# A change to a kernel

A Trainium2 kernel in Tile for eight cores. Each change is traced through the code before it is run; then its result is given, and at the end why.

## The inputs

From the reference program:

~~~python
D_MODEL = 1024
BATCH = 1
SEQ = 1024
DEPTH = 1
GRID_W = 64
CTX_LEN = 256
N_HEADS = 8
N_KV_HEADS = 2
HEAD_DIM = 128
Q_GROUP = N_HEADS // N_KV_HEADS
ATTN_WIDTH = N_HEADS * HEAD_DIM
KV_WIDTH = N_KV_HEADS * HEAD_DIM
ROPE_AXIS_DIM = HEAD_DIM // 2
ROPE_THETA = 10000.0
Q_BLOCK = 128
D_HYENA = D_MODEL // 2
HYENA_ORDER = 2
FILTER_EMB_DIM = 33
FILTER_HIDDEN = 64
FILTER_INNER = 2
DECAY_TARGET = 1e-2
FAST_DECAY_PCT = 0.3
SLOW_DECAY_PCT = 1.5
N_BRANCHES = 2
D_FF = 2816
CONV_W = 3
RMS_EPS = 1e-6
PROJ_WIDTH = ATTN_WIDTH + 2 * KV_WIDTH + (HYENA_ORDER + 1) * D_HYENA + N_BRANCHES * D_MODEL
N_MOD = 6
kernel_name = 'hybrid_gqa_hyena_convffn_prefix_dit'
_first_inputs = setup_float32
~~~

The reference program's inputs, by name, type and shape, before any split over the cores:

~~~text
x: bfloat16 [1, 1024, 1024]
c: bfloat16 [1, 1024]
ctx: bfloat16 [1, 256, 1024]
c_ctx: bfloat16 [1024]
w_mod: bfloat16 [1, 1024, 6144]
b_mod: bfloat16 [1, 6144]
norm1_w: bfloat16 [1, 1024]
norm2_w: bfloat16 [1, 1024]
w_in: bfloat16 [1, 1024, 5120]
b_in: bfloat16 [1, 5120]
q_norm_w: bfloat16 [1, 128]
k_norm_w: bfloat16 [1, 128]
hy_conv_w: bfloat16 [1, 3, 1536]
hy_conv_b: bfloat16 [1, 1536]
filt_w1: bfloat16 [1, 33, 64]
filt_b1: bfloat16 [1, 64]
filt_w_inner: bfloat16 [1, 2, 64, 64]
filt_b_inner: bfloat16 [1, 2, 64]
filt_freq: bfloat16 [1, 64]
filt_w_out: bfloat16 [1, 64, 2048]
hy_skip: bfloat16 [1, 2, 512]
w_attn_out: bfloat16 [1, 1024, 1024]
w_hy_out: bfloat16 [1, 512, 1024]
w_o: bfloat16 [1, 1024, 1024]
b_o: bfloat16 [1, 1024]
w_up: bfloat16 [1, 1024, 5632]
b_up: bfloat16 [1, 5632]
ffn_conv_w: bfloat16 [1, 3, 5632]
ffn_conv_b: bfloat16 [1, 5632]
w_down: bfloat16 [1, 2816, 1024]
b_down: bfloat16 [1, 1024]
final_norm_w: bfloat16 [1024]
~~~

## The kernel

This version passes the check below. Parts that the changes do not touch are left out, as marked.

~~~python
import math
from contextlib import ExitStack
import numpy as np
import ml_dtypes
import concourse.bass as bass
from concourse import mybir
from concourse.kernels.custom_comms.operand import DstId, remote_transfer
from concourse.libnrt import PhysicalAddress, get_dma_mask_from_physical, logical_to_physical_core_id
from concourse.kernels.custom_comms.mesh import tile_mesh_allgather_device, tile_mesh_alltoall_device
AF = mybir.ActivationFunctionType
OP = mybir.AluOpType
AX = mybir.AxisListType
BF = mybir.dt.bfloat16
F32 = mybir.dt.float32
ET = mybir.EngineType
G8 = [list(range(8))]
# ... lines 17 to 65 left out
def kernel(tc, ins, outs):
    nc = tc.nc
    V, S, T, P = nc.vector, nc.scalar, nc.tensor, nc.gpsimd
# ... lines 69 to 72 left out
    sb = es.enter_context(tc.sbuf_pool(name="sb", bufs=1))
# ... lines 74 to 80 left out
    ld = nc.sync.dma_start
# ... lines 82 to 90 left out
    es.enter_context(tc.manual_schedule(engines={ET.PE, ET.Activation, ET.DVE, ET.Pool, ET.SP}))
# ... lines 92 to 95 left out
    mhalf = sb.tile([128, 8], F32, name="mhalf")
    V.memset(mhalf[:], -0.5)
    warm = sb.tile([128, 1], F32, name="warm")
    crow = sb.tile([2, 128], BF, name="crow")
    ld(out=crow[0:1], in_=ins["c"][0:1, :])
    P.dma_start(out=crow[1:2], in_=ins["c_ctx"][:].unsqueeze(0))
# ... lines 102 to 111 left out
    P.dma_start(out=fw1b[0:33, 0], in_=ins["filt_w1"][0])
    P.dma_start(out=fw1b[:, 1:3], in_=ins["filt_w_inner"][0].rearrange("j a b -> a j b"))
    P.dma_start(out=prh[0:1, 0:64], in_=ins["filt_freq"][0:1])
    P.dma_start(out=prh[1:2, 0:64], in_=ins["filt_b1"][0:1])
    P.dma_start(out=prh[2:4, 0:64], in_=ins["filt_b_inner"][0])
    zT = mid.tile([33, 1024], F32, name="zT", tag="h8")
    P.dma_start(out=zT[:], in_=K["z"][:])
    S.activation(out=warm[:], in_=mhalf[:, 0:1], func=AF.Tanh)
    xb = sb.tile([128, 1024], BF, name="xb")
    ld(out=xb[:], in_=ins["x"][0])
    cxb = mid.tile([32, 1024], BF, name="cxb", tag="b2", bufs=4)
    ld(out=cxb[:], in_=ins["ctx"][0])
    prow = sb.tile([64, 128], BF, name="prow")
    ld(out=prow[0:8], in_=ins["norm1_w"][0].rearrange("(k p) -> k p", p=128))
    ld(out=prow[8:16], in_=ins["norm2_w"][0].rearrange("(k p) -> k p", p=128))
    ld(out=prow[16:64], in_=ins["b_mod"][0].rearrange("(k p) -> k p", p=128))
    wkv = sb.tile([128, 8, 512], BF, name="wkv", tag="W10")
    for k in range(0, 8, 2):
        ld(out=wkv[:, k:k + 2], in_=ins["w_in"][0, 128 * k:128 * k + 256, 1024:1536].rearrange("(k p) c -> p k c", p=128))
    rope = mid.tile([128, 2, 128], F32, name="rope", tag="rope")
    ld(out=rope[:], in_=K["rope"][bass.ds(pid * 128, 128)])
    wn = mid.tile([128, 2, 128], BF, name="wn")
    ld(out=wn[:, 1], in_=ins["k_norm_w"][0:1].to_broadcast([128, 128]))
    ld(out=wn[:, 0], in_=ins["q_norm_w"][0:1].to_broadcast([128, 128]))
    brow = sb.tile([10, 512], BF, name="brow")
    ld(out=brow[0:10], in_=ins["b_in"][0].rearrange("(r c) -> r c", c=512))
    wq = sb.tile([128, 8, 1024], BF, name="wq", tag="B16")
# ... lines 139 to 150 left out
    sc_ = "j (s c) -> j s c"
    ld(out=prl[0:1].rearrange(sc_, s=2), in_=bin_h[0:2, ch].unsqueeze(0))
    ld(out=prl[2:5].rearrange(sc_, s=2), in_=cw_h[:, 0:2, ch])
    ld(out=prl[8:9].rearrange(sc_, s=2), in_=cb_h[0:2, ch].unsqueeze(0))
    ld(out=prl[1:2, 0:64], in_=bin_h[2:3, ch])
    ld(out=prl[5:8, 0:64], in_=cw_h[:, 2, ch])
    ld(out=prl[9:10, 0:64], in_=cb_h[2:3, ch])
    wout = mid.tile([64, 4, 64], BF, name="wout")
    ld(out=wout[:], in_=ins["filt_w_out"][0].rearrange("a (q c) -> a q c", q=4)[:, :, ch])
    dec = mid.tile([128, 8, 2, 64], BF, name="dec", tag="dec")
    ld(out=dec[:], in_=K["dec"][bass.ds(pid, 1)].rearrange("o p a b c -> (o p) a b c"))
    rot = mid.tile([128, 4, 2, 4], F32, name="rot")
    ld(out=rot[:], in_=K["rot"][:])
    skip = mid.tile([128, 2, 64], BF, name="skip")
    for o in range(2):
        ld(out=skip[:, o], in_=ins["hy_skip"][0, o:o + 1, ch].to_broadcast([128, 64]))
# ... lines 167 to 172 left out
        ld(out=wmod2[:, 512 * j:512 * j + 512], in_=ins["w_mod"][0, :, 2048 + 512 * j:2560 + 512 * j])
# ... lines 174 to 180 left out
    ld(out=perm[:], in_=K["perm"][bass.ds(pid, 1)].rearrange("o p a b -> (o p) a b"))
# ... lines 182 to 184 left out
    ld(out=frow[0:6], in_=ins["ffn_conv_w"][0].rearrange("j (a c) -> (j a) c", a=2)[:, fsl])
    ld(out=frow[6:8], in_=ins["ffn_conv_b"][0].rearrange("(a c) -> a c", a=2)[:, fsl])
    ld(out=frow[8:10], in_=ins["b_up"][0].rearrange("(a c) -> a c", a=2)[:, fsl])
    def bias_mm(dst, r, n, start, idt=ident, kr=10):
        T.matmul(dst, idt[0:kr, r:r + 1].to_broadcast([kr, n]), brow[0:kr, :], start=start, stop=not start)
    def rstd(dst, ss, n, inv):
        p = ss.shape[0]
        V.tensor_scalar(out=dst, in0=ss, scalar1=inv, scalar2=1e-6, op0=OP.mult, op1=OP.add)
        P.tensor_tensor(out=dst, in0=dst, in1=mhalf[0:p, 0:n], op=OP.pow)
    hp = []
    for g in range(2):
        hp.append(mid.tile([128, 1026], F32, name=f"hp{g}", tag=f"hp{g}"))
        P.memset(hp[g][:, 0:1], 0.0)
        P.memset(hp[g][:, 1025:1026], 0.0)
# ... lines 199 to 205 left out
    S.activation(out=cth[:, 0:2], in_=cps[:, 0:2], func=AF.Tanh, scale=0.5)
    S.activation(out=warm[:], in_=mhalf[:, 0:1], func=AF.Sin)
    V.tensor_scalar(out=cth[:, 2:4], in0=cth[:, 0:2], scalar1=0.5, scalar2=0.5, op0=OP.mult, op1=OP.add)
    cT = sb.tile([128, 2], BF, name="cT")
    V.tensor_tensor(out=cT[:], in0=cps[:, 0:2], in1=cth[:, 2:4], op=OP.mult)
# ... lines 211 to 216 left out
    V.tensor_copy(out=msb[:], in_=mps[:, 0:32])
# ... lines 218 to 221 left out
        V.tensor_copy(out=fw1[0:33, 0], in_=fw1b[0:33, 0])
        V.tensor_copy(out=fw1[:, 1:3], in_=fw1b[:, 1:3])
        php = mmt("php", BF, [128, 1024])
        T.transpose(php[:, 0:4], prh, ident[0:4, 0:4])
        V.tensor_copy(out=hcol[:, 0:4], in_=php[:, 0:4])
        V.tensor_scalar(out=fsc[:, 0:1], in0=hcol[0:64, 0:1], scalar1=1.0 / (2 * math.pi), scalar2=None, op0=OP.mult)
        V.tensor_tensor(out=fsc[:, 1:4], in0=hcol[0:64, 1:4], in1=fsc[:, 0:1].to_broadcast([64, 3]), op=OP.mult)
# ... lines 229 to 233 left out
    def mlp_mm(l):
        kk = 33 if l == 0 else 64
        cur = mlp["x"]
        mlp["ps"] = [mmt(f"fps{l}{n}") for n in range(2)]
        for n in range(2):
            T.matmul(mlp["ps"][n][0:64, :], fw1[0:kk, l], cur[0:kk, 512 * n:512 * n + 512], start=True, stop=True)
    def mlp_act(l):
        mlp["y"] = [mid.tile([64, 512], F32, name=f"fy{l}{n}", tag="fy", bufs=2) for n in range(2)]
        for n in range(2):
            S.activation(out=mlp["y"][n][:], in_=mlp["ps"][n][0:64, :], func=AF.Identity, scale=fsc[:, 0:1], bias=fsc[:, 1 + l:2 + l])
    def mlp_red(l, n):
        y = mlp["y"][n]
        y2 = mid.tile([64, 512], F32, name=f"fz{l}{n}", tag="fz", bufs=1)
        V.tensor_scalar(out=y2[:], in0=y[:], scalar1=MAGIC, scalar2=MAGIC, op0=OP.add, op1=OP.subtract)
        V.tensor_tensor(out=y[:], in0=y[:], in1=y2[:], op=OP.subtract)
    def mlp_sin(l, n):
# ... lines 250 to 252 left out
        dst = nxt[0:64, 512 * n:512 * n + 512] if l < 2 else hid[:, 514 * n:514 * n + 512]
        S.activation(out=dst, in_=mlp["y"][n][:], func=AF.Sin, scale=6.283185)
# ... lines 255 to 258 left out
    st = sb.tile([128, 8], F32, name="st")
# ... lines 260 to 262 left out
    with tc.collective(replica_groups=G8, shared_outs=[mall[:]], sems=1) as cc:
        cc.remote_dma_broadcast_einops(mall[:], msb[:], remote_sem=cc.sems[0], repeat="R p f -> S p R f")
        S.activation(out=xn[:], in_=xb[:], func=AF.Square, accum_out=st[:, 0:1])
        S.activation(out=cxn[:], in_=cxb[:], func=AF.Square, accum_out=st[0:32, 1:2])
        rstd(st[:, 2:3], st[:, 0:1], 1, 1.0 / 1024)
        rstd(st[0:32, 3:4], st[0:32, 1:2], 1, 1.0 / 1024)
        pcp = mmt("pcp", BF, [128, 1024])
        T.transpose(pcp[:, 0:64], prow[:], ident[0:64, 0:64])
        V.tensor_copy(out=col[:], in_=pcp[:, 0:64])
        V.tensor_scalar(out=xn[:], in0=xb[:], scalar1=st[:, 2:3], scalar2=None, op0=OP.mult)
        V.tensor_scalar(out=cxn[:], in0=cxb[:], scalar1=st[0:32, 3:4], scalar2=None, op0=OP.mult)
# ... lines 274 to 281 left out
        cc.wait_inc(cc.sems[0], 16, acquire=[mall[:]])
# ... lines 283 to 286 left out
    V.reduce_sum(out=mv[:].rearrange("p j k b -> p (j k b)"), in_=mall[:].rearrange("p r f -> p f r"), axis=AX.X)
    V.tensor_tensor(out=mvf, in0=mvf, in1=col[:, 16:32].unsqueeze(2).to_broadcast([128, 16, 2]), op=OP.add)
    A1 = sb.tile([128, 8, 2], F32, name="A1")
    V.scalar_tensor_tensor(out=A1[:], in0=mv[:, 1], scalar=1.0, in1=col[:, 0:8].unsqueeze(2).to_broadcast([128, 8, 2]), op0=OP.add, op1=OP.mult)
    for k in range(4):
        S.activation(out=hTx[1][:, k, :], in_=xtp[1][:, k, :], func=AF.Identity, scale=A1[:, 4 + k, 0:1], bias=mv[:, 0, 4 + k, 0:1])
        V.tensor_scalar(out=hTx[0][:, k, :], in0=xtp[0][:, k, :], scalar1=A1[:, k, 0:1], scalar2=mv[:, 0, k, 0:1], op0=OP.mult, op1=OP.add)
    htmp = mid.tile([128, 8, 32], F32, name="htmp", tag="fz", bufs=1)
    V.tensor_tensor(out=htmp[:], in0=ctp[:, :, 0:32], in1=A1[:, :, 1:2].to_broadcast([128, 8, 32]), op=OP.mult)
    V.tensor_tensor(out=hTc[:], in0=htmp[:], in1=mv[:, 0, :, 1:2].to_broadcast([128, 8, 32]), op=OP.add)
# ... lines 297 to 302 left out
        V.scalar_tensor_tensor(out=TB[:, i, 0], in0=rope[:, 0], scalar=sc, in1=wn[:, i], op0=OP.mult, op1=OP.mult)
# ... lines 304 to 308 left out
    def rope_mul(src, nh, i, t):
        w = nh * 128
        t1, t2 = t[:, 0:w], t[:, 512:512 + w]
        V.tensor_tensor(out=t1.rearrange("p (h d) -> p h d", d=128), in0=src.rearrange("p (h d) -> p h d", d=128),
                        in1=TB[:, i, 0:1, :].to_broadcast([128, nh, 128]), op=OP.mult)
        s4 = src.rearrange("p (h a b) -> p h a b", h=nh, b=2)
# ... lines 315 to 319 left out
    def head_ss(src, dst, nh, p):
        for h in range(nh):
            junk = mid.tile([128, 128], BF, name=f"jk{nxt_i()}", tag="jk", bufs=1)
            S.activation(out=junk[0:p, :], in_=src[:, 128 * h:128 * h + 128], func=AF.Square, accum_out=dst[:, h:h + 1])
# ... lines 324 to 331 left out
    with tc.collective(replica_groups=G8, shared_outs=[hTall[0][:], hTall[1][:], kva[:]], sems=2) as cc:
        cc.remote_dma_broadcast_einops(hTall[0][:], hTx[0][:].rearrange("p k t -> p (k t)"), remote_sem=cc.sems[0], repeat="R p f -> S p R f")
        cc.remote_dma_broadcast_einops(hTall[1][:], hTx[1][:].rearrange("p k t -> p (k t)"), remote_sem=cc.sems[0], repeat="R p f -> S p R f")
# ... lines 335 to 354 left out
        S.activation(out=kvown[:, 256:512], in_=kvps[:, 256:512], func=AF.Copy)
        V.tensor_tensor(out=t1, in0=t1, in1=t2, op=OP.add)
# ... lines 357 to 360 left out
        S.activation(out=kcn[:, 256:512], in_=kvcps[0:32, 256:512], func=AF.Copy)
        V.tensor_tensor(out=kn[:].rearrange("p (h d) -> p h d", d=128), in0=t1.rearrange("p (h d) -> p h d", d=128),
                        in1=kss[:, 2:4].unsqueeze(2).to_broadcast([128, 2, 128]), op=OP.mult)
        rstd(kcst[:, 2:4], kcst[:, 0:2], 2, 1.0 / 128)
        V.tensor_tensor(out=kcq[:].rearrange("p (h d) -> p h d", d=128), in0=kvcps[0:32, 0:256].rearrange("p (h d) -> p h d", d=128),
                        in1=wn[0:32, 1:2, :].to_broadcast([32, 2, 128]), op=OP.mult)
        V.tensor_tensor(out=kcn[:, 0:256].rearrange("p (h d) -> p h d", d=128), in0=kcq[:].rearrange("p (h d) -> p h d", d=128),
                        in1=kcst[:, 2:4].unsqueeze(2).to_broadcast([32, 2, 128]), op=OP.mult)
# ... lines 369 to 374 left out
        V.tensor_copy(out=kvown[:, 0:256], in_=ktp[:, 0:256])
        V.tensor_copy(out=kvown[:, 512:640], in_=ktp[:, 256:384])
        cc.remote_dma_broadcast_einops(kva[:], kvown[:], remote_sem=cc.sems[1], repeat="R p f -> S p R f")
# ... lines 378 to 383 left out
        def q_copy(n):
            S.activation(out=qsb[:, 512 * n:512 * n + 512], in_=qps[n][:], func=AF.Copy)
        qpend = {}
        def q_post(n, part):
            sl = slice(512 * n, 512 * n + 512)
            if part == 0:
                qpend[n] = rope_mul(qsb[:, sl], 4, 0, tq)
            else:
                t1, t2 = qpend[n]
                V.tensor_tensor(out=qn[:, sl], in0=t1, in1=t2, op=OP.add)
# ... lines 394 to 397 left out
        def q_T(n):
# ... lines 399 to 401 left out
            S.activation(out=qT[:, 512 * n:512 * n + 512], in_=qtp[:, 0:512], func=AF.Copy)
# ... lines 403 to 417 left out
        S.activation(out=warm[:], in_=mhalf[:, 0:1], func=AF.Exp)
        cc.wait_inc(cc.sems[1], 16, acquire=[kva[:]])
        cc.wait_inc(cc.sems[0], 32, acquire=[hTall[0][:], hTall[1][:]])
    kcT = mid.tile([128, 2, 2, 256], BF, name="kcT", tag="kcT")
    V.tensor_copy(out=kcT[:].rearrange("p a b (r t) -> p (a b) r t", r=8),
                  in_=kva[:, :, 512:640].rearrange("p r (q t) -> p q r t", q=4))
# ... lines 424 to 426 left out
    def cols(o, s):
        c0 = o + 256 * (s % 2) + (s % 4) // 2
        return slice(c0, c0 + 255, 2)
# ... lines 430 to 439 left out
    def taps_post(t2):
# ... lines 441 to 447 left out
        P.tensor_tensor(out=hs[:, 0, 2 * t2:2 * t2 + 2], in0=a_, in1=b_, op=OP.add)
        V.tensor_tensor(out=hs[:, 1, 2 * t2:2 * t2 + 2], in0=a_, in1=b_, op=OP.subtract)
    skf = mid.tile([128, 128], F32, name="skf")
    fbx = {}
    def mk_fb():
        FB = fbx["FB"] = mid.tile([128, 4, 8, 128], BF, name="FB", tag="F8")
        P.tensor_tensor(out=FB[:, :, 0], in0=hs[:, 0, 0:4], in1=hs[:, 0, 4:8], op=OP.add)
        V.tensor_tensor(out=FB[:, :, 1], in0=hs[:, 1, 0:4], in1=hs[:, 1, 4:8], op=OP.add)
        V.tensor_tensor(out=FB[:, :, 2], in0=hs[:, 0, 0:4], in1=hs[:, 0, 4:8], op=OP.subtract)
        V.tensor_tensor(out=FB[:, :, 3], in0=hs[:, 1, 0:4], in1=hs[:, 1, 4:8], op=OP.subtract)
        V.tensor_scalar(out=skf[:], in0=skip[:].rearrange("p o c -> p (o c)"), scalar1=1.0 / (2 * L), scalar2=None, op0=OP.mult)
        V.tensor_scalar(out=FB[:, :, 4:8], in0=FB[:, :, 0:4], scalar1=-1.0, scalar2=None, op0=OP.mult)
# ... lines 460 to 466 left out
    def filt(ph):
# ... lines 468 to 478 left out
        for lh in range(2):
            m1 = mid.tile([128, 128], F32, name=f"m1_{ph}{lh}", tag="m1", bufs=4)
            S.activation(out=m1[:], in_=kps[:, 256 * lh:256 * lh + 128], func=AF.Copy, scale=rot[:, ph, lh, 2:3])
            m1s.append(m1)
        pend["filt", ph] = kps, m1s
    def filt_post(ph):
        kps, m1s = pend["filt", ph]
        m2s = []
        for lh in range(2):
            m2 = mid.tile([128, 128], F32, name=f"m2_{ph}{lh}", tag="m2", bufs=2)
            m2s.append(m2)
            V.scalar_tensor_tensor(out=m2[:], in0=kps[:, 256 * lh:256 * lh + 128], scalar=rot[:, ph, lh, 0:1], in1=skf[:], op0=OP.mult, op1=OP.add)
        for i, ms in ((0, m2s), (1, m1s)):
            for lh in range(2):
                V.scalar_tensor_tensor(out=Kt[:, i, ph, lh], in0=kps[:, 256 * lh + 128:256 * lh + 256], scalar=rot[:, ph, lh, 1 + 2 * i:2 + 2 * i], in1=ms[lh][:], op0=OP.mult, op1=OP.add)
    uT = mid.tile([128, 8, 192], BF, name="uT")
    hu, htm = {}, {}
    def stream_mm(g, h):
# ... lines 497 to 503 left out
        pend["st", g, h] = hps
# ... lines 505 to 507 left out
    def stream_ev(g, h):
        o, n = ((0, 128), (128, 64))[g]
        hps, p = pend["st", g, h], hu[g]
        S.activation(out=p[0:n, 1 + 512 * h:513 + 512 * h], in_=hps[0:n, :], func=AF.Identity, bias=hcol[0:n, 4 + g:5 + g])
        if h == 0:
            htm[g] = t4(f"hc{g}")
        P.tensor_scalar(out=htm[g][0:n, 512 * h:512 * h + 512], in0=p[0:n, 1 + 512 * h:513 + 512 * h], scalar1=hcol[0:n, 7 + 3 * g:8 + 3 * g],
                        scalar2=hcol[0:n, 12 + g:13 + g], op0=OP.mult, op1=OP.add)
    def stream_conv(g):
# ... lines 517 to 521 left out
        V.scalar_tensor_tensor(out=tmp[0:n, :], in0=p[0:n, 0:1024], scalar=w[0], in1=tmp[0:n, :], op0=OP.mult, op1=OP.add)
        V.scalar_tensor_tensor(out=u[0:n, 0:512], in0=p[0:n, 2:514], scalar=w[2], in1=tmp[0:n, 0:512], op0=OP.mult, op1=OP.add)
        V.scalar_tensor_tensor(out=u[0:n, 1023:511:-1], in0=p[0:n, 514:1026], scalar=w[2], in1=tmp[0:n, 512:1024], op0=OP.mult, op1=OP.add)
        hu[g] = u
    def stream_T(g):
# ... lines 527 to 531 left out
        S.activation(out=uT[:, :, o:o + n], in_=utp[:], func=AF.Copy)
    hy = {}
    def mkX(o):
        z = uT[:, :, 128:192] if o == 0 else hy["zn"][:]
        X = mid.tile([128, 4, 4, 64], BF, name=f"X{o}", tag="X", bufs=1)
        V.tensor_tensor(out=X[:, :, 0], in0=z[:, 0:4], in1=z[:, 4:8], op=OP.add)
        V.tensor_tensor(out=X[:, :, 2], in0=z[:, 0:4], in1=z[:, 4:8], op=OP.subtract)
        V.tensor_scalar(out=X[:, 2:4, 1], in0=X[:, 2:4, 2], scalar1=-1.0, scalar2=None, op0=OP.mult)
        V.tensor_scalar(out=X[:, 2:4, 3], in0=X[:, 2:4, 0], scalar1=-1.0, scalar2=None, op0=OP.mult)
# ... lines 541 to 555 left out
    def prod(o):
# ... lines 557 to 561 left out
        V.tensor_tensor(out=pr[:, 0], in0=a, in1=kc, op=OP.mult)
        V.tensor_tensor(out=pr[:, 1], in0=b, in1=ks, op=OP.mult)
        V.tensor_tensor(out=Y[:, 0, :, 1::-1, :], in0=pr[:, 0], in1=pr[:, 1], op=OP.add)
        V.tensor_tensor(out=pr[:, 2], in0=b, in1=kc, op=OP.mult)
        V.tensor_tensor(out=pr[:, 3], in0=a, in1=ks, op=OP.mult)
        V.tensor_tensor(out=Y[:, 1, :, 1::-1, :], in0=pr[:, 2], in1=pr[:, 3], op=OP.subtract)
        V.tensor_scalar(out=Y[:, :, :, 2], in0=Y[:, :, :, 0], scalar1=-1.0, scalar2=None, op0=OP.mult)
        hy["Y"] = Y
    def inv(o):
        Y = hy["Y"]
        yps = mmt(f"y{o}")
        for tau in range(4):
            for ph in range(4):
                for pm in range(2):
# ... lines 576 to 580 left out
                    T.matmul(yps[:, 128 * tau:128 * tau + 128], dft[:, pm, ph, 128 * tau:128 * tau + 128], pair(Y[:, pm, ph], i, j),
                             start=(ph == 0 and pm == 0), stop=(ph == 3 and pm == 1))
        yv = yps[:].rearrange("p (t e c) -> p t e c", t=4, e=2)
        db = hy["db"] = mid.tile([128, 4, 64], F32, name=f"db{o}", tag="rope")
        S.activation(out=db[:], in_=yv[:, :, 1], func=AF.Copy)
        hy["y"] = yps[:].rearrange("p (t e c) -> p t e c", t=4, e=2)
    def gate(o):
# ... lines 588 to 592 left out
        V.tensor_tensor(out=zn[:, 0:4], in0=y[:, :, 0], in1=db[:], op=OP.add)
        V.tensor_tensor(out=zn[:, 4:8], in0=y[:, :, 0], in1=db[:], op=OP.subtract)
# ... lines 595 to 607 left out
    def gatep(n):
# ... lines 609 to 614 left out
        S.activation(out=gt[0][:, 512 * n:512 * n + 512], in_=gps[:], func=AF.Tanh, scale=0.5)
# ... lines 616 to 629 left out
    def score_post(h):
# ... lines 631 to 635 left out
        S.activation(out=pe[:], in_=sc[:, 0:1280], func=AF.Exp, scale=rq[:, h:h + 1], bias=mx[:, 1:2], accum_out=mx[:, 2:3])
# ... lines 637 to 642 left out
    def ptrans(h):
# ... lines 644 to 646 left out
        for half in range(2):
# ... lines 648 to 651 left out
            S.activation(out=PT[:, 5 * half:5 * half + 5, :].rearrange("p a b -> p (a b)"), in_=ptp[:, 0:640], func=AF.Copy)
        ovs[h] = ptp[:, 768:1024].bitcast(F32)
    def pv(h):
# ... lines 655 to 660 left out
        S.activation(out=ob[:], in_=ovs[h], func=AF.Copy, scale=mx[:, 3:4])
    def o_T(h0, h1):
# ... lines 663 to 665 left out
        S.activation(out=oT[:, h0:h1].rearrange("p a b -> p (a b)"), in_=otp[:, 0:128 * (h1 - h0)], func=AF.Copy)
    def mod2_mm():
# ... lines 668 to 670 left out
        S.activation(out=msb2[:], in_=mps2[:, 0:32], func=AF.Copy)
# ... lines 672 to 680 left out
    woo = sb.tile([128, 8, 1024], BF, name="woo", tag="B16")
    fnw = sb.tile([128, 1024], BF, name="fnw")
    def ld_w1():
# ... lines 684 to 687 left out
        ld(out=fnw[:], in_=ins["final_norm_w"][:].unsqueeze(0).to_broadcast([128, 1024]))
# ... lines 689 to 692 left out
    def ffn_cols():
# ... lines 694 to 699 left out
        V.tensor_tensor(out=fcb[:], in0=fcol[:, :, 0:2], in1=fcol[:, :, 2:4], op=OP.add)
        V.tensor_tensor(out=fcb[:], in0=fcb[:], in1=fcol[:, :, 4:6], op=OP.add)
        V.tensor_tensor(out=fcb[:], in0=fcb[:], in1=fcol[:, :, 8:10], op=OP.mult)
        V.tensor_tensor(out=fcb[:], in0=fcb[:], in1=fcol[:, :, 6:8], op=OP.add)
# ... lines 704 to 715 left out
    def mk_grow(i, fac):
# ... lines 717 to 719 left out
        for n in range(2):
# ... lines 721 to 725 left out
            S.activation(out=grw[0][:, i, 512 * n:512 * n + 512], in_=gp[:], func=AF.Copy, scale=fac)
    def mul_wo(ks):
        for k in ks:
            P.tensor_tensor(out=woo[:, k], in0=woo[:, k], in1=grw[0][:, 0], op=OP.mult)
    def fold_x():
        t_ = t4("xpb")
        P.tensor_tensor(out=t_[:], in0=bob[:], in1=grw[0][:, 0], op=OP.mult)
        P.tensor_tensor(out=t_[:], in0=t_[:], in1=t_[:], op=OP.add)
        P.tensor_tensor(out=t_[:], in0=t_[:], in1=xb[:], op=OP.add)
        P.tensor_copy(out=xb[:], in_=t_[:])
        P.tensor_tensor(out=xl[:], in0=t_[:], in1=xb[:], op=OP.subtract)
    def fold_dn():
        for j in range(3):
            m = (128, 128, 96)[j]
            P.tensor_tensor(out=wdn[0:m, j], in0=wdn[0:m, j], in1=grw[0][0:m, 1], op=OP.mult)
        P.tensor_tensor(out=grw[0][:, 1], in0=grw[0][:, 1], in1=bob2[0][:], op=OP.mult)
# ... lines 742 to 745 left out
    def mod2_ag():
        tile_mesh_allgather_device(tc, mall2[:], msb2[:], "R p f -> S p R f", replica_groups=G8)
    def mod2_post():
        V.reduce_sum(out=mv2[:].rearrange("p j k -> p (j k)"), in_=mall2[:].rearrange("p r f -> p f r"), axis=AX.X)
        V.tensor_tensor(out=mv2[:].rearrange("p j k -> p (j k)"), in0=mv2[:].rearrange("p j k -> p (j k)"), in1=col[:, 32:64], op=OP.add)
        V.scalar_tensor_tensor(out=A2[:], in0=mv2[:, 2], scalar=1.0, in1=col[:, 8:16], op0=OP.add, op1=OP.mult)
# ... lines 752 to 761 left out
    def a2a_send():
        hya.append(mid.tile([128, 2, 8, 64], BF, name="hya", tag="why"))
        with tc.collective(replica_groups=G8, shared_outs=[hya[0][:]], sems=1) as cc:
            for par in range(2):
                cc.remote_dma_broadcast_einops(hya[0][:, par], hy["zs"][:, par], remote_sem=cc.sems[0], rearrange="R P S F -> S P R F")
            cc.wait_inc(cc.sems[0], 32, acquire=[hya[0][:]])
# ... lines 768 to 777 left out
    def hyena_cols():
        plp = mmt("plp", BF, [128, 1024])
        T.transpose(plp[:, 0:10], prl, ident[32:42, 32:42])
        S.activation(out=hcol[:, 4:14], in_=plp[:, 0:10], func=AF.Copy)
# ... lines 782 to 790 left out
    S.activation(out=vctx[:].rearrange("p a b c -> p (a b c)"), in_=vcp[:, 0:512], func=AF.Copy)
# ... lines 792 to 807 left out
        if h0 == 0:
            aop.extend(mmt(f"aop{n}") for n in range(2))
        for n in range(2):
            for h in range(h0, h1):
                T.matmul(aop[n][:], oT[:, h], wao[h // 4][:, h % 4, 512 * n:512 * n + 512], start=(h == 0), stop=(h == 7))
    hyx, mixh = {}, []
    def hyp_mm():
        hyx["ps"] = hyp = cur_ps[0].tile([128, 1536], F32, name="hyp", tag="sc", bufs=1)
        for q in range(4):
            for par in range(2):
                T.matmul(hyp[:, 128 * q:128 * q + 128], hya[0][:, par, 2 * q:2 * q + 2].rearrange("p a b -> p (a b)"), perm[:, par], start=(par == 0), stop=(par == 1))
        hyT = hyx["T"] = mid.tile([128, 4, 128], BF, name="hyT", tag="rope")
        V.tensor_copy(out=hyT[:].rearrange("p a b -> p (a b)"), in_=hyp[:, 0:512])
    def hop_mm(n):
        if n == 0:
            mixh.append(mid.tile([128, 1024], BF, name="mixh", tag="kcT"))
        hop = hyx["ps"][:, 512 + 512 * n:1024 + 512 * n]
        for q in range(4):
            T.matmul(hop, hyx["T"][:, q], who[0][:, q, 512 * n:512 * n + 512], start=(q == 0), stop=(q == 3))
    def hop_post():
        for n in range(2):
            V.scalar_tensor_tensor(out=mixh[0][:, 512 * n:512 * n + 512], in0=gt[0][:, 1024 + 512 * n:1536 + 512 * n], scalar=1.0,
                                   in1=hyx["ps"][:, 512 + 512 * n:1024 + 512 * n], op0=OP.add, op1=OP.mult)
    SLOT = [
        [[(stream, 1, 1)], [(taps, 2), (taps, 3), (taps_post, 2), (taps_post, 3), (q_post, 1, 1), (stream, 0, 0), mod2_mm, mod2_ag]],
        [[mk_fb, (q_T, 1), (stream, 0, 1)], [(filt, 0), (stream_conv, 1), (filt, 1)]],
        [[(filt_post, 0), (filt_post, 1), (filt, 2)], [(filt, 3), (filt_post, 2), (stream_T, 1), (mkX, 0), (filt_post, 3)]],
        [[(fwd, 0), (prod, 0)], [(gatep, 0), (gatep, 1), ld_w2, mod2_post, mk_hb, (mk_grow, 0, 0.5), fold_x, (mul_wo, range(8)), (stream_conv, 0)]],
        [[(inv, 0), (o_T, 0, 4), (stream_T, 0), (gate, 0), (mkX, 1)], [(gatep, 2)]],
        [[(fwd, 1), (prod, 1)], [(gatep, 3), ld_who, ld_ffn, ld_bd, (mk_grow, 1, 1.0)]],
        [[(inv, 1), (gate, 1), a2a_send], [(aop_mm, 0, 4), (o_T, 4, 7), ffn_cols]],
        [[(aop_mm, 4, 7)], [hyp_mm, fold_dn, (hop_mm, 0), (hop_mm, 1), hop_post]],
    ]
    for h in range(8):
        if h < 7:
            score_mm(h + 1)
        ptrans(h)
        if h == 0:
            stream_ev(1, 0)
        if h < 7:
            score_post(h + 1)
        else:
            recip(7)
        seq(*SLOT[h][0])
        pv(h)
        seq(*SLOT[h][1])
    o_T(7, 8)
    aop_mm(7, 8)
    mixb = mid.tile([128, 1024], BF, name="mixb", tag="b2", bufs=4)
    for n in range(2):
        sl = slice(512 * n, 512 * n + 512)
        V.scalar_tensor_tensor(out=mixb[:, sl], in0=gt[0][:, sl], scalar=1.0, in1=aop[n][:], op0=OP.add, op1=OP.mult)
    es_ps.close()
    es_ps = ExitStack()
    cur_ps[0], cur_ps[1] = es_ps.enter_context(tc.psum_pool(name="psC", bufs=1, reuse_waits="tile")), 8
    wop = [mmt(f"wop{n}") for n in range(2)]
    for n in range(2):
        sl = slice(512 * n, 512 * n + 512)
        T.matmul(wop[n][:], ident[:], xb[:, sl], start=True, stop=False)
        T.matmul(wop[n][:], ident[:], xl[:, sl], start=False, stop=False)
    mixT = mid.tile([128, 1024], BF, name="mixT", tag="b2", bufs=4)
    for n in range(2):
        mtp = mmt(f"mtp{n}")
        for k in range(4 * n, 4 * n + 4):
            for i, m_ in enumerate((mixh[0], mixb)):
                T.matmul(mtp[:, 128 * (k % 4):128 * (k % 4) + 128], m_[:, 128 * k:128 * k + 128], ident[:], start=(i == 0), stop=(i == 1))
        S.activation(out=mixT[:, 512 * n:512 * n + 512], in_=mtp[:, 0:512], func=AF.Copy)
    x2 = mid.tile([128, 1024], BF, name="x2", tag="b2", bufs=4)
    xnew = sb.tile([128, 1024], F32, name="xnew")
    def xnew_add(n):
        sl = slice(512 * n, 512 * n + 512)
        V.tensor_tensor(out=xnew[:, sl], in0=wop[n][:], in1=grw[0][:, 1, sl], op=OP.add)
    sqj = mid.tile([128, 512], BF, name="sqj", tag="X")
    for n in range(2):
        for k in range(4):
            T.matmul(wop[n][:], mixT[:, 128 * k:128 * k + 128], woo[:, k, 512 * n:512 * n + 512], start=False, stop=False)
    for n in range(2):
        sl = slice(512 * n, 512 * n + 512)
        for k in range(4, 8):
            T.matmul(wop[n][:], mixT[:, 128 * k:128 * k + 128], woo[:, k, sl], start=False, stop=(k == 7))
# ... lines 888 to 895 stand in the diff
            V.tensor_copy(out=x2[:, sl], in_=wop[n][:])
    jps = mmt("jps")
    def spin(n):
        for _ in range(n):
            T.matmul(jps[:], ident[:], xb[:, 0:512], start=True, stop=True)
    spin(6)
    dg = mid.tile([128, 128], BF, name="dg", tag="jk", bufs=1)
    V.tensor_scalar(out=dg[:], in0=ident[:], scalar1=st[:, 7:8], scalar2=None, op0=OP.mult)
    h2 = [sb.tile([128, 2, 128], BF, name=f"h2{i}") for i in range(4)]
    h2a = [sb.tile([128, 2, 8, 256], BF, name=f"h2a{i}", tag=f"D{i}") for i in range(2)]
    h2all = [h2a[i // 2][:, i % 2] for i in range(4)]
    xnew_add(1)
    with tc.collective(replica_groups=G8, shared_outs=h2all, sems=4) as cc:
        for n in range(2):
            x2p = mmt(f"x2p{n}", F32, [128, 4, 128])
            for k in range(4 * n, 4 * n + 4):
                T.matmul(x2p[:, k % 4], x2[:, 128 * k:128 * k + 128], dg[:], start=True, stop=True)
            for i in range(2 * n, 2 * n + 2):
                for k in range(2 * i, 2 * i + 2):
                    if n:
                        S.activation(out=h2[i][:, k % 2], in_=x2p[:, k % 4], func=AF.Identity, scale=A2[:, k:k + 1], bias=mv2[:, 1, k:k + 1])
                    else:
# ... lines 918 to 923 stand in the diff
    h2v = [h2all[k // 2].rearrange("p r (k t) -> p r k t", k=2)[:, :, k % 2] for k in range(8)]
    es_ps.close()
    fs = es.enter_context(tc.sbuf_pool(name="fs", bufs=1, reuse_waits="tile"))
    ps2 = es.enter_context(tc.psum_pool(name="ps2", bufs=1, reuse_waits="tile"))
    def pst(name):
        return ps2.tile([128, 512], F32, name=name, tag="up", bufs=8)
    MS = (128, 128, 96)
    acts = {}
    def up(j):
        m = MS[j]
        pss = [[pst(f"ups{j}{a}{h}") for h in range(2)] for a in range(2)]
        if j:
            order = [(a, k, h) for h in range(2) for a in range(2) for k in range(8)]
        else:
            order = [(a, k, h) for k0 in (0, 2) for a in range(2) for k in (k0, k0 + 1) for h in range(2)]
            order += [(a, k, h) for h in range(2) for a in range(2) for k in range(4, 8)]
        for a, k, h in order:
            T.matmul(pss[a][h][0:m, :], wup[a][:, k, 128 * j:128 * j + m], h2v[k][:, 4 * h:4 * h + 4], start=(k == 0), stop=(k == 7))
        return pss
    def conv(j, pss, mid_half=None):
        m = MS[j]
        us = fs.tile([128, 2, 1024], F32, name=f"fu{j}", tag="fu", bufs=2)
        sv = fs.tile([128, 2], F32, name=f"sv{j}")
        act = acts[j] = fs.tile([128, 1024], BF, name=f"act{j}")
        w = [[fcol[0:m, j, 2 * i + a:2 * i + a + 1] for a in range(2)] for i in range(3)]
        def tap(a, i, dst, src):
            V.scalar_tensor_tensor(out=us[0:m, a, dst], in0=src, scalar=w[i][a], in1=us[0:m, a, dst], op0=OP.mult, op1=OP.add)
        for h in range(2):
            o = 512 * h
            g0, g1 = (0, 511) if h == 0 else (511, 1024)
            for a in range(2):
                S.activation(out=us[0:m, a, o:o + 512], in_=pss[a][h][0:m, :], func=AF.Identity, scale=w[1][a], bias=fcb[0:m, j, a:a + 1])
            if h and mid_half:
                mid_half()
            for a in range(2):
                p = pss[a][h][0:m, :]
                tap(a, 0, slice(o + 1, o + 512), p[:, 0:511])
                if h == 0:
                    V.tensor_copy(out=sv[0:m, a:a + 1], in_=p[:, 511:512])
                else:
                    tap(a, 2, slice(511, 512), p[:, 0:1])
            for a in range(2):
                p = pss[a][h][0:m, :]
                tap(a, 2, slice(o, o + 511), p[:, 1:512])
                if h:
                    tap(a, 0, slice(512, 513), sv[0:m, a:a + 1])
                c = 1023 * h
                V.tensor_tensor(out=us[0:m, a, c:c + 1], in0=us[0:m, a, c:c + 1], in1=feb[0:m, j, a, h:h + 1], op=OP.add)
                if a == 0:
                    S.activation(out=us[0:m, 0, g0:g1], in_=us[0:m, 0, g0:g1], func=AF.Gelu_apprx_tanh)
            (V if j == 2 else P).tensor_tensor(out=act[0:m, g0:g1], in0=us[0:m, 0, g0:g1], in1=us[0:m, 1, g0:g1], op=OP.mult)
    dns = {}
    PC = ((0, 512), (512, 256), (768, 256))
    PC = ((0, 512), (512, 256), (768, 256))
    def down(n, i, js=(0, 1, 2)):
        c0, w = PC[n]
        g = 512 // w
        if js[0] == 0:
            dns[n, i] = pst(f"dn{n}{i}")[:].rearrange("p (g w) -> p g w", w=w)
        for e in range(g):
            t = g * i + e
            for j in js:
                T.matmul(dns[n, i][:, e], acts[j][0:MS[j], 128 * t:128 * t + 128], wdn[0:MS[j], j, c0:c0 + w], start=(j == 0), stop=(j == 2))
    snd = [fs.tile([128, 8, w], BF, name=f"snd{n}") for n, (c0, w) in enumerate(PC)]
    rcv = [fs.tile([128, 8, w], BF, name=f"rcv{n}") for n, (c0, w) in enumerate(PC)]
    def evac(n, i, act=None):
        g = 512 // PC[n][1]
        if i % 2 if act is None else act:
            S.activation(out=snd[n][:, g * i:g * i + g], in_=dns[n, i], func=AF.Copy)
        else:
            V.tensor_copy(out=snd[n][:, g * i:g * i + g], in_=dns[n, i])
    def early():
        for t in range(3):
            down(0, t)
            evac(0, t, True)
        for t in range(3, 8):
            down(0, t, (0, 1))
    conv(0, up(0))
    conv(1, up(1))
    conv(2, up(2), early)
    xh2 = fs.tile([128, 1024], BF, name="xh2")
# ... lines 1005 to 1012 stand in the diff
        yps.append(pst(f"yps{n}"))
        d = yps[n][:, 0:w]
        for i, t_ in enumerate((xh2, xl2)):
# ... lines 1016 to 1025 stand in the diff
            down(0, t, (2,))
            evac(0, t)
        send(0)
        for n in range(1, 3):
            for i in range(4):
# ... lines 1031 to 1069 stand in the diff
~~~

## The check

Each version is built for the chip and then run in the instruction-level simulator with its race detector on. The run must end, and the outputs must be finite and agree with the reference within bounds. A version can fail by a data race, a semaphore race, a deadlock, NaN or inf, wrong values, a read of memory that it has not written, or a refusal by the build. The simulator fills memory that was never written with NaN and refuses most reads of bytes that still belong to an earlier tile. Tile gives a tile its slot at its first write; tiles of one tag take their slots in the order in which the code first writes them, while other ready work may be reordered; a deadlock over slots is found when the kernel is built.

## Change 1, to the kernel above

~~~diff
--- before.py
+++ after.py
@@ -888,8 +888,8 @@
         S.activation(out=sqj[:], in_=wop[n][:], func=AF.Square, accum_out=st[:, 4 + n:5 + n])
         if n == 0:
             V.tensor_copy(out=x2[:, sl], in_=wop[n][:])
+            V.tensor_scalar(out=st[:, 6:7], in0=st[:, 4:5], scalar1=1.0 / 1024, scalar2=1e-6, op0=OP.mult, op1=OP.add)
             xnew_add(0)
-            V.tensor_scalar(out=st[:, 6:7], in0=st[:, 4:5], scalar1=1.0 / 1024, scalar2=1e-6, op0=OP.mult, op1=OP.add)
         else:
             V.tensor_scalar(out=st[:, 7:8], in0=st[:, 5:6], scalar1=1.0 / 1024, scalar2=st[:, 6:7], op0=OP.mult, op1=OP.add)
             P.tensor_tensor(out=st[:, 7:8], in0=st[:, 7:8], in1=mhalf[:, 0:1], op=OP.pow)
@@ -918,6 +918,8 @@
                         V.tensor_scalar(out=h2[i][:, k % 2], in0=x2p[:, k % 4], scalar1=A2[:, k:k + 1], scalar2=mv2[:, 1, k:k + 1], op0=OP.mult, op1=OP.add)
                 cc.remote_dma_broadcast_einops(h2all[i], h2[i][:].rearrange("p k t -> p (k t)"), remote_sem=cc.sems[i], repeat="R p f -> S p R f")
         spin(9)
+        oall = sb.tile([128, 8, 513], F32, name="oall", tag="B16")
+        P.memset(oall[:], 0.0)
         for i in range(4):
             cc.wait_inc(cc.sems[i], 16, acquire=[h2all[i]])
     es_mid.close()
@@ -1005,8 +1007,6 @@
     xl2 = fs.tile([128, 1024], BF, name="xl2")
     P.tensor_copy(out=xh2[:], in_=xnew[:])
     P.tensor_tensor(out=xl2[:], in0=xnew[:], in1=xh2[:], op=OP.subtract)
-    oall = sb.tile([128, 8, 1024], BF, name="oall", tag="B16")
-    P.memset(oall[:], 0.0)
     yps = []
     def gather(n):
         c0, w = PC[n]
@@ -1016,10 +1016,12 @@
             T.matmul(d, ident[:], t_[:, c0:c0 + w], start=(i == 0), stop=False)
         for r in range(8):
             T.matmul(d, ident[:], rcv[n][:, r], start=False, stop=(r == 7))
-    yb = fs.tile([128, 1024], BF, name="yb")
-    z = fs.tile([128, 1024], F32, name="z")
+    ybf = fs.tile([128, 513], F32, name="ybf")
+    yb = ybf[:].bitcast(BF)
+    yrs = ybf[:, 512:513]
+    sqj2 = fs.tile([128, 512], BF, name="sqj2")
     s2 = fs.tile([128, 8], F32, name="s2")
-    with tc.collective(replica_groups=G8, shared_outs=[t_[:] for t_ in rcv], sems=3) as cc:
+    with tc.collective(replica_groups=G8, shared_outs=[t_[:] for t_ in rcv] + [oall[:]], sems=6) as cc:
         def send(n):
             cc.remote_dma_broadcast_einops(rcv[n][:], snd[n][:], remote_sem=cc.sems[n], rearrange="R P S F -> S P R F")
         for t in range(3, 8):
@@ -1031,39 +1033,49 @@
                 down(n, i)
                 evac(n, i)
             send(n)
+        def to_core0(n):
+            c0, w = PC[n]
+            sl = slice(c0 // 2, (c0 + w) // 2 + (1 if n == 2 else 0))
+            for arm in tc.SwitchCoreId([ET.Pool], n=256):
+                node = arm.node_id_4
+                rank = arm.logical % 8
+                ps = int(arm) % 128
+                phys = [logical_to_physical_core_id(arm.logical - rank + r, node, trn_type="TRN2") for r in range(8)]
+                masks = [get_dma_mask_from_physical(p, phys[0]) for p in phys]
+                assert phys[rank] == ps and all(p // 8 == ps // 8 for p in phys)
+                pa = PhysicalAddress.from_phys(phys[0])
+                if rank:
+                    cc.remote_dma_fused([remote_transfer(dst_ids=[DstId(rid=pa.rid, pnc=pa.pnc)], dma_engine_mask=masks[rank],
+                                                         remote_sem=cc.sems[3 + n].sem, src=ybf[:, sl], dst=oall[:, rank, sl])])
+                elif n == 2:
+                    for i in range(3):
+                        cc.wait_inc(cc.sems[3 + i], sum(bin(m_).count("1") for m_ in masks[1:]), acquire=[oall[:]])
+        for n in range(3):
+            cc.wait_inc(cc.sems[n], 16, acquire=[rcv[n][:]])
         for n in range(3):
             c0, w = PC[n]
-            cc.wait_inc(cc.sems[n], 16, acquire=[rcv[n][:]])
             gather(n)
             d = yps[n][:, 0:w]
-            S.activation(out=yb[:, c0:c0 + w], in_=d, func=AF.Square, accum_out=s2[:, n:n + 1])
+            S.activation(out=sqj2[:, 0:w], in_=d, func=AF.Square, accum_out=s2[:, n:n + 1])
+            if n == 2:
+                V.tensor_scalar(out=s2[:, 4:5], in0=s2[:, 2:3], scalar1=1.0 / 1024, scalar2=s2[:, 3:4], op0=OP.mult, op1=OP.add)
+                P.tensor_tensor(out=yrs, in0=s2[:, 4:5], in1=mhalf[:, 0:1], op=OP.pow)
+            V.tensor_tensor(out=yb[:, c0:c0 + w], in0=d, in1=fnw[:, c0:c0 + w], op=OP.mult)
             if n == 1:
                 V.tensor_tensor(out=s2[:, 3:4], in0=s2[:, 0:1], in1=s2[:, 1:2], op=OP.add)
                 V.tensor_scalar(out=s2[:, 3:4], in0=s2[:, 3:4], scalar1=1.0 / 1024, scalar2=1e-6, op0=OP.mult, op1=OP.add)
-            if n < 2:
-                V.tensor_tensor(out=z[:, c0:c0 + w], in0=d, in1=fnw[:, c0:c0 + w], op=OP.mult)
-    V.tensor_scalar(out=s2[:, 4:5], in0=s2[:, 2:3], scalar1=1.0 / 1024, scalar2=s2[:, 3:4], op0=OP.mult, op1=OP.add)
-    P.tensor_tensor(out=s2[:, 5:6], in0=s2[:, 4:5], in1=mhalf[:, 0:1], op=OP.pow)
-    V.tensor_tensor(out=z[:, 768:1024], in0=yps[2][:, 0:256], in1=fnw[:, 768:1024], op=OP.mult)
-    S.activation(out=yb[:, 0:384], in_=z[:, 0:384], func=AF.Copy, scale=s2[:, 5:6])
-    V.tensor_scalar(out=yb[:, 384:1024], in0=z[:, 384:1024], scalar1=s2[:, 5:6], scalar2=None, op0=OP.mult)
-    ld(out=out[0, 0:128], in_=yb[:])
-    with tc.collective(replica_groups=G8, shared_outs=[oall[:]], sems=1) as cc:
-        for arm in tc.SwitchCoreId([ET.Pool], n=256):
-            node = arm.node_id_4
-            rank = arm.logical % 8
-            ps = int(arm) % 128
-            phys = [logical_to_physical_core_id(arm.logical - rank + r, node, trn_type="TRN2") for r in range(8)]
-            masks = [get_dma_mask_from_physical(p, phys[0]) for p in phys]
-            assert phys[rank] == ps and all(p // 8 == ps // 8 for p in phys)
-            pa = PhysicalAddress.from_phys(phys[0])
-            if rank:
-                cc.remote_dma_fused([remote_transfer(dst_ids=[DstId(rid=pa.rid, pnc=pa.pnc)], dma_engine_mask=masks[rank],
-                                                     remote_sem=cc.sems[0].sem, src=yb[:], dst=oall[:, rank])])
-            else:
-                cc.wait_entry_barrier(synchronizes=[oall[:]])
-                cc.wait_inc(cc.sems[0], sum(bin(m_).count("1") for m_ in masks[1:]), acquire=[oall[:]])
-    for r, e in ((1, 3), (3, 5), (5, 8)):
-        ld(out=out[0, 128 * r:128 * e].rearrange("(r p) d -> p r d", p=128), in_=oall[:, r:e])
+            to_core0(n)
+    yo = fs.tile([128, 8, 1024], BF, name="yo")
+    def scale(r, act):
+        sf = ybf[:] if r == 0 else oall[:, r]
+        src, sc_ = sf.bitcast(BF), sf[:, 512:513]
+        if act:
+            S.activation(out=yo[:, r], in_=src[:, 0:1024], func=AF.Copy, scale=sc_)
+        else:
+            V.tensor_scalar(out=yo[:, r], in0=src[:, 0:1024], scalar1=sc_, scalar2=None, op0=OP.mult)
+    for r, e in ((0, 1), (1, 2), (2, 4), (4, 6), (6, 8)):
+        for i in range(r, e):
+            scale(i, i in (4, 6))
+        ld(out=out[0, 128 * r:128 * e].rearrange("(r p) d -> p r d", p=128), in_=yo[:, r:e])
     es_ps.close()
     es.close()
~~~

### Trace

1. The hunks in order.
 - Hunk 1: the `st[:, 6:7]` `tensor_scalar` moves in front of `xnew_add(0)`, both on the Vector engine.
 - Hunk 2: `oall` (sb, tag "B16") becomes F32 [128, 8, 513]. Its allocation and Pool memset move into the h2 collective, after `spin(9)`.
 - Hunk 3: the old `oall` and memset go.
 - Hunk 4: `yb` and `z` go. `ybf` F32 [128, 513] arrives with `yb` as a BF view and `yrs` as column 512, plus `sqj2`. The collective shares `rcv` and `oall` and has 6 semaphores.
 - Hunk 5: `to_core0(n)` sends thirds of `ybf`. The three `rcv` waits are hoisted, and the norm factor goes into `yrs`. The second collective, with its `wait_entry_barrier`, goes. `yo` (fs, [128, 8, 1024] BF) and `scale` are added, and the output leaves in five stores.

2. Hunk 1. `st[:, 6:7]` is made from `st[:, 4:5]`, which the n=0 Square accumulates just above. `xnew_add(0)` reads `wop[0]` and `grw[0]` and writes `xnew`. The two share no bytes, so the swap is harmless. The n=1 reader of `st[:, 6:7]` is still later.

3. Tag "B16". Its visible sequence is `wq`, `woo`, `oall`, each [128, 8, 1024] BF, or 16384 B per partition. The new `oall` is 8*513*4 = 16416 B, and the slot takes the maximum, so sb grows by 32 B plus any padding.
 Could the earlier memset wait for something behind it? The last readers of `woo` are the `wop[n]` matmuls with `stop=(k == 7)`, before the Squares and `spin(6)`. The memset is a Pool instruction behind the h2 sends, and nothing those matmuls need comes after it. Between the new and old positions, the printed code first-writes no other B16 tile. No slot cycle follows.

4. Bytes of `ybf`. BF columns c map to fp32 column c//2. For PC = (0,512), (512,256), (768,256), `sl` is 0:256, 256:384 and 384:513, the last including `yrs`.
 - n=0: the Vector multiply writes BF 0:512, then `to_core0(0)` reads fp32 0:256.
 - n=1: BF 512:768 is written, then fp32 256:384 is sent.
 - n=2: `P.tensor_tensor(out=yrs...)` and BF 768:1024 are both written, then 384:513 is sent.
 Every sent byte is written before its send, and later writes are disjoint from earlier sends. The three thirds cover all 513 columns of `oall[:, rank]`.

5. Statistics. `s2[:, 3:4]` is made at the end of n=1 from `s2[:, 0:1]` and `s2[:, 1:2]`. At n=2 the Vector engine reads `s2[:, 2:3]`, accumulated just above, and `s2[:, 3:4]`. Both are written first. `s2[:, 4:5]` then feeds Pool's `pow` with `mhalf`, an SBUF operand, so Pool touches no PSUM.
 `sqj2` is [128, 512] and w is 512, 256, 256, so it stays in bounds. Square and the multiply by `fnw` read the same PSUM bank from two engines. The Trainium skill's PSUM page says simultaneous reads collide, but these are tracked tile accesses that Tile's bank-level dependencies serialise. That closes.

6. Semaphores and waits. `sems[0..2]` still receive one broadcast each and are awaited at 16. Hoisting puts waits 0, 1, 2 ahead of all gathers. All `send(n)` calls precede them in the code, and no send depends on a gather, so nothing circular arises.
 For semaphore 3+n on core 0, ranks 1 to 7 each send one transfer with `masks[rank]`. The wait is `sum(bin(m_).count("1") for m_ in masks[1:])`, the total of those seven masks. Formerly one semaphore took one full-row transfer per rank with that same sum. Now three semaphores take one transfer per rank each, with a wait each for i = 0, 1, 2. An increment of third 0 cannot meet the wait for third 2, since the semaphores differ. On ranks 1 to 7 nobody increments or awaits 3..5.

7. The removed barrier. Could a remote write reach core 0's `oall` before its memset or while `woo` lived there? `oall` is now in `shared_outs` of the collective whose `rcv` broadcasts every core sends, and the memset precedes that collective's entry. The removed `wait_entry_barrier` sat in the arm where rank 0 sent nothing. Now rank 0 also issues `send(0..2)`, under the same entry as any other rank.
 A second ordering exists too. A rank's third 0 needs its `rcv` data, which include core 0's `send(0)`. That send is a Pool-queue matter as far as the printed code shows, and the builder's own choice of engine is not printed. The collective's entry is the line that closes this: `shared_outs=[...] + [oall[:]]`.

8. Arms. `to_core0` runs three Pool switches. In rank 0 arms, n=0 and n=1 emit nothing, and n=2 emits three waits with `acquire=[oall[:]]`. Whether an empty arm is accepted is not shown by any printed line, and no printed line rejects it. Pool order is: waits 0..2, switch 0, switch 1, `pow`, switch 2. `pow` needs only the Scalar and Vector engines, which wait on matmuls behind the earlier `rcv` waits. No cycle.

9. `scale`. For r=0 it reads the local `ybf`, fully written. For r=1..7 it reads `oall[:, r]` after the switch whose arm acquires it. Ranks other than 0 read the memset zeros, so 0*0 stays finite and never-written memory is not touched. On core 0, rows 1..7 are complete after the three waits, and row 0 of `oall` is not read.
 `sf.bitcast(BF)` is [128, 1026] and the slice 0:1024 excludes the fp32 factor. `sf[:, 512:513]` is an fp32 [128, 1] pointer scalar, legal for ACTIVATE scale and `tensor_scalar`. Reading a partition's own row only, no operand crosses partitions.

10. Output. Groups (0,1), (1,2), (2,4), (4,6), (6,8) cover 0..7. Each store follows the `scale` calls of its rows; Vector does all but 4 and 6. The `(r p) d -> p r d` view matches `yo[:, r:e]`, and BF matches the earlier `yb` store.
 Numerically, each element is bf16(d*fnw) times fp32 rstd, rounded again: two bf16 roundings instead of one, under about 1% relative. The factor is constant per row, so moving it after the weight is algebraically exact.

11. Space. The fs pool loses 4096 + 2048 and gains 2052 + 1024 + 16384, about 13 KiB. The visible fs total is `fu` 16384, `act` 6144, `snd` and `rcv` 32768, `xh2` and `xl2` 4096, `ybf` 2052, `sqj2` 1024, `yo` 16384: near 77 KiB with the small tiles. It opens after `es_mid.close()`, where mid has been freed. The sb total cannot be formed because its declarations are partly left out. Mid's visible tags alone exceed 50 KiB, with several large ones unprinted, so an overflow is possible but not indicated.

12. Weighing. No certain fault emerged. The riskiest new access is the remote write into core 0's `oall`, closed by its place in `shared_outs` after the memset and by the three waits with matching sums. The remaining doubts are the unprinted sb total and the empty arms. The forecast is a pass.

Verdict before the run: it passes the check (chance of passing: 77 in 100).

### Result

The version passed the check.

## Why change 1 passed

A near version produced NaN or inf:

~~~text
concourse.bass_interp.WorkerFailure: Worker process crashed during simulation: 2 (exit code 1), 3 (exit code 1), 8 (exit code 1)
Worker 2 raised bass_rust.NonfiniteError: yb_1946 has 1 nan elements, 0.0030281007751937986%
(The other workers' errors are in this exception's `raised`, and on stderr.)
~~~

From that version to this one:

~~~diff
--- before.py
+++ after.py
@@ -919,5 +919,5 @@
                 cc.remote_dma_broadcast_einops(h2all[i], h2[i][:].rearrange("p k t -> p (k t)"), remote_sem=cc.sems[i], repeat="R p f -> S p R f")
         spin(9)
-        oall = sb.tile([128, 8, 1026], BF, name="oall", tag="B16")
+        oall = sb.tile([128, 8, 513], F32, name="oall", tag="B16")
         P.memset(oall[:], 0.0)
         for i in range(4):
@@ -1017,6 +1017,7 @@
         for r in range(8):
             T.matmul(d, ident[:], rcv[n][:, r], start=False, stop=(r == 7))
-    yb = fs.tile([128, 1026], BF, name="yb")
-    yrs = yb[:, 1024:1026].bitcast(F32)
+    ybf = fs.tile([128, 513], F32, name="ybf")
+    yb = ybf[:].bitcast(BF)
+    yrs = ybf[:, 512:513]
     sqj2 = fs.tile([128, 512], BF, name="sqj2")
     s2 = fs.tile([128, 8], F32, name="s2")
@@ -1035,5 +1036,5 @@
         def to_core0(n):
             c0, w = PC[n]
-            sl = slice(c0, c0 + w + (2 if n == 2 else 0))
+            sl = slice(c0 // 2, (c0 + w) // 2 + (1 if n == 2 else 0))
             for arm in tc.SwitchCoreId([ET.Pool], n=256):
                 node = arm.node_id_4
@@ -1046,5 +1047,5 @@
                 if rank:
                     cc.remote_dma_fused([remote_transfer(dst_ids=[DstId(rid=pa.rid, pnc=pa.pnc)], dma_engine_mask=masks[rank],
-                                                         remote_sem=cc.sems[3 + n].sem, src=yb[:, sl], dst=oall[:, rank, sl])])
+                                                         remote_sem=cc.sems[3 + n].sem, src=ybf[:, sl], dst=oall[:, rank, sl])])
                 elif n == 2:
                     for i in range(3):
@@ -1067,6 +1068,6 @@
     yo = fs.tile([128, 8, 1024], BF, name="yo")
     def scale(r, act):
-        src = yb if r == 0 else oall[:, r]
-        sc_ = src[:, 1024:1026].bitcast(F32)
+        sf = ybf[:] if r == 0 else oall[:, r]
+        src, sc_ = sf.bitcast(BF), sf[:, 512:513]
         if act:
             S.activation(out=yo[:, r], in_=src[:, 0:1024], func=AF.Copy, scale=sc_)
~~~

The delicate place is the last third of a row, which carries bf16 data and one fp32 factor through a single DMA. `ybf = fs.tile([128, 513], F32, name="ybf")` keeps it right: the DMA reads `ybf[:, sl]` and writes `oall[:, rank, sl]` as F32.

The near version held the row as 1026 BF columns, stored the factor through `yb[:, 1024:1026].bitcast(F32)` and sent `src=yb[:, sl]`. The message's 1 nan in 0.0030281% is one element in 33024, which is 128*258: the n=2 send, columns 768:1026. No other operand on `yb` has 258 columns. The low half of an fp32 factor is an arbitrary 16-bit pattern, and read as bf16 it can be a NaN.

As F32 the danger does not return. A pair of bf16 columns makes an fp32 whose exponent is that of its upper, finite bf16, so it is finite, and the factor is read whole as `sf[:, 512:513]`. `src[:, 0:1024]` leaves the factor's halves out of every BF read.

The rule fits the message and the diff together: the simulator checks an operand that is read for finiteness in the dtype of the view through which it is read. A plain DMA copy between equal dtypes should move the same bytes on a chip (not run).

The trace in hindsight. The forecast was right, but the deciding point was only half reached. Step 9 noted that "the slice 0:1024 excludes the fp32 factor", and never asked how the send's dtype reads the bf16 pairs.

Step 8 is false in "Pool order is: waits 0..2": `cc.wait_inc` by default executes nothing and holds no engine. Later accesses to `rcv[n]` or `oall` wait. Its "n=2 emits three waits" is false for the same reason: those lines execute nothing in the arm.

Step 6 is false in "On ranks 1 to 7 nobody increments or awaits 3..5": the join pads those arms up to rank 0's totals.

Step 10 is false in "moving it after the weight": the factor already came after `fnw`, as `z` was scaled by `s2[:, 5:6]`. Only the bf16 rounding in between is new.

Recounted, step 11's sums hold (78852 bytes, growth 13316). Steps 8 and 11 left empty arms and the sb total open; the pass settles both for the build. The barrier's removal passes too, as step 7 argued.

To carry over. When bf16 data and a packed fp32 scalar share one transfer, check the dtype of the view through which the DMA reads: a bf16 view of the scalar's low half can be NaN to the simulator, while an F32 view of finite bf16 pairs stays finite.
